# A change to a kernel

A Trainium2 kernel in raw Bass. Each change is traced through the code before it is run; then its result is given, and at the end why.

## The inputs

From the reference program:

~~~python
D_MODEL = 1024
BATCH = 1
SEQ = 256
DEPTH = 1
HEAD_DIM = 64
NSA_HEADS = 8
NSA_GROUPS = 2
NSA_REP = NSA_HEADS // NSA_GROUPS
CMP_BLOCK = 32
CMP_STRIDE = 16
CMP_HIDDEN = 256
SEL_BLOCK = 64
SEL_TOPK = 16
NSA_WINDOW = 512
NSA_QBLOCK = 128
SWA_HEADS = 8
SWA_KV_HEADS = 2
SWA_REP = SWA_HEADS // SWA_KV_HEADS
SWA_WINDOW = 128
SWA_QBLOCK = 128
D_FF = 4 * D_MODEL
NUM_BUCKETS = 32
MAX_DISTANCE = 1024
N_BIAS_HEADS = NSA_HEADS + SWA_HEADS
RMS_EPS = 1e-6
NSA_Q_DIM = NSA_HEADS * HEAD_DIM
NSA_KV_DIM = NSA_GROUPS * HEAD_DIM
SWA_Q_DIM = SWA_HEADS * HEAD_DIM
SWA_KV_DIM = SWA_KV_HEADS * HEAD_DIM
IN_SIZES = (NSA_Q_DIM,) + (NSA_KV_DIM,) * 6 + (3 * NSA_HEADS, SWA_Q_DIM, SWA_KV_DIM, SWA_KV_DIM, D_MODEL, D_MODEL)
IN_DIM = int(sum(IN_SIZES))
IN_OFFSETS = tuple(int(o) for o in np.cumsum(IN_SIZES)[:-1])
EPS = 1e-6
POOL_WINDOWS = (2, 4, 8, 16)
POOL_GROUPS = 4
POOL_WIDTH = D_MODEL // 2
POOL_GROUP_DIM = POOL_WIDTH // POOL_GROUPS
DN_HEADS = 8
CONV_WIDTH = 4
def setup_inputs(seed=0):
    out = dict(first_inputs(seed))
    for name, value in second_inputs(seed + 1).items():
        if name != "x":
            out[name + "_2"] = value
    return out
def setup_inputs(seed=0):
    import zlib
    import numpy as np
    out = dict(_drawn_inputs(seed))
    spreads = {}
    factors = {'attn_sinks': 6.288, 'dn_norm_w_2': 4.043, 'ffn_norm_w_2': 2.957}
    for name, (base, spread) in spreads.items():
        noise = np.random.default_rng([zlib.crc32(name.encode()), seed]).standard_normal(out[name].shape)
        drawn = base * np.exp(spread * noise) if base else spread * noise
        out[name] = jnp.asarray(drawn.astype(out[name].dtype))
    for name, factor in factors.items():
        out[name] = (out[name] * factor).astype(out[name].dtype)
    return out
~~~

## The kernel

This version passes the check below. Parts that the changes do not touch are left out, as marked.

~~~python
import math
from contextlib import ExitStack
import concourse.bass as bass
import numpy as np
from concourse import mybir
P = 128
T = 256
D = 1024
KC = D // P
F32 = mybir.dt.float32
F32R = mybir.dt.float32r
BF16 = mybir.dt.bfloat16
# ... lines 13 to 18 left out
RAW = 4
OPEN = 2
SPLIT = 4
# ... lines 22 to 27 left out
DELTA_HEADS = (range(0, 3), range(3, 6), range(6, 8))
def second_order():
    made = [(n, h) for hs in DELTA_HEADS for n in "kqv" for h in hs]
# ... lines 31 to 42 left out
POOL_SCALE = 80
# ... lines 44 to 46 left out
class Queue:
# ... lines 48 to 51 left out
    def __call__(self, fn, *after):
        self.items.append((fn, after, self.sem, 1))
        self.count += 1
        return (self.sem, self.count)
    def dma(self, dst, src, sem, value, *after):
        self.items.append((lambda e: e.dma_start(dst, src), after, sem, 16))
        return (sem, value)
    def play(self, eng):
        passed = {}
        for fn, after, sem_up, up in self.items:
            need = {}
            for sem, value in flat(after):
                if passed.get(sem.name, 0) < value:
                    need[sem.name] = (sem, max(value, need.get(sem.name, (sem, 0))[1]))
            for name, (sem, value) in need.items():
# ... lines 67 to 69 left out
class DmaQueue:
# ... lines 71 to 74 left out
    def __call__(self, dst, src, sem, *after):
        self.items.append((dst, src, sem, after))
        self.sems[sem.name] = sem
        self.count[sem.name] = self.count.get(sem.name, 0) + 16
        return (sem, self.count[sem.name])
    def play(self, eng):
        passed = {}
        for dst, src, sem, after in self.items:
# ... lines 83 to 86 left out
            eng.dma_start(dst, src).then_inc(sem, 16)
# ... lines 88 to 99 left out
class Bank:
    def __init__(self, t):
        self.t = t
        self.free = None
IN_OFF = {"q_n": 0, "kc": 512, "vc": 640, "ks": 768, "vs": 896, "kw": 1024, "vw": 1152, "g_n": 1280,
# ... lines 105 to 109 left out
def v_cols():
    gates = [IN_OFF["g_n"] + (4 * g + r) * 3 + i for i in range(3) for r in range(4) for g in range(2)]
    return np.r_[IN_OFF["vs"]:IN_OFF["vs"] + 128, IN_OFF["vw"]:IN_OFF["vw"] + 128,
                 IN_OFF["v_s"]:IN_OFF["v_s"] + 128, np.array(gates)]
def piece_plan():
# ... lines 115 to 136 left out
    wide = cols("w_mlp_in", 0, 32)
    mlp = wide[0:3]
    for f in range(32):
        mlp += wide[f + 3:f + 4]
        mlp.append(("row", "w_mlp_out", f))
    add("mlp", mlp)
    add("second", [{"ba": ("ba",), "pool": ("pool",), "pup": ("pup", "w_pool_up_2", i)}.get(n) or cols("w_in_2", IN2_OFF.get(n, 0) + P * i, 1)[0]
# ... lines 144 to 148 left out
WIDTH = {"v": 2 * VCOLS, "ba": P, "pool": 4 * P}
def pack_piece(w, item):
    kind, name = item[0], item[-1] if len(item) < 3 else item[1]
    out = np.zeros((P, D), np.float32)
    if kind == "cols":
        out[:] = w[name][:, item[2]].reshape(KC, P, P).transpose(1, 0, 2).reshape(P, D)
# ... lines 155 to 157 left out
    elif kind == "up":
        rows = np.concatenate([head_cols(0, r) for r in range(4)])
        m = w[name][rows][:, 256 * item[2]:256 * item[2] + 256]
        out[:] = m.reshape(4, P, 256).transpose(1, 0, 2).reshape(P, D)
# ... lines 162 to 166 left out
    elif kind == "pup":
        m = w[name][:, 256 * item[2]:256 * item[2] + 256]
        out[:] = m.reshape(4, P, 256).transpose(1, 0, 2).reshape(P, D)
    elif kind == "row":
        out[:] = w[name][P * item[2]:P * item[2] + P]
    elif kind == "cmp":
        m = w[name][512 * item[2]:512 * item[2] + 512]
        out[:] = m.reshape(4, P, 256).transpose(1, 0, 2).reshape(P, D)
# ... lines 175 to 183 left out
def constants():
# ... lines 185 to 212 left out
    return {"cst": c, "oh": oh, "blocks": blocks, "share": share.reshape(1, 4 * T),
            "iota": np.broadcast_to(p.astype(np.float32), (1, P)).copy()}
def pack(w):
# ... lines 216 to 238 left out
    a["fnw"] = w["final_norm_w_2"].reshape(1, D)
    keys = np.stack([w["peer_keys_1_2"], w["peer_keys_2_2"]], axis=1)
    a["keys"] = np.ascontiguousarray(keys.reshape(16, P, P).transpose(2, 0, 1))
    a["down"] = np.ascontiguousarray(w["peer_down_2"].reshape(P, P, KC, P).transpose(0, 3, 2, 1)).reshape(P, P, D)
    a["uprow"] = w["peer_up_2"].reshape(P, P, D)
    return a
class Core:
    def __init__(self, nc, ctx):
        self.nc = nc
        self.ctx = ctx
        sem = self.sem
        self.pe = Queue(sem("s_pe"))
        self.act = Queue(sem("s_act"))
# ... lines 252 to 258 stand in the diff
        return self.ctx.enter_context(self.nc.semaphore(name))
    def mem(self, name, shape, dtype, at):
        size = int(np.prod(shape[1:])) * (2 if dtype == BF16 else 4)
        assert self.base + at + size <= self.end, (name, self.base + at + size - self.end)
        return self.nc.alloc_sbuf_tensor_at(name, list(shape), dtype, offset=self.base + at)
    def mm(self, out, lhsT, rhs, start, stop, *after):
        return self.pe(lambda e: e.matmul(out, lhsT, rhs, start=start, stop=stop, skip_group_check=True), *after)
    def mms(self, calls, *after):
        def run(e):
            for out, lhsT, rhs, start, stop in calls:
                last = e.matmul(out, lhsT, rhs, start=start, stop=stop, skip_group_check=True)
            return last
        return self.pe(run, *after)
    def transposes(self, calls, *after):
        def run(e):
            for out, src, ident in calls:
                last = e.transpose(out, src, ident)
            return last
        return self.pe(run, *after)
    def fn(self, out, src, func, *after, bias=None, scale=None, accum=None):
        kw = {}
        if bias is not None:
            kw["bias"] = bias
        if scale is not None:
            kw["scale"] = scale
        if accum is not None:
            kw["accum_out"] = accum
        return self.act(lambda e: e.activation(out, src, func, **kw), *after)
    @staticmethod
    def copy(q, out, src, *after):
        return q(lambda e: e.tensor_copy(out, src), *after)
# ... lines 290 to 293 left out
    def tt(q, out, a, b, op, *after):
        return q(lambda e: e.tensor_tensor(out, a, b, op), *after)
    @staticmethod
    def ts(q, out, a, s1, s2, op0, op1, *after):
        if op1 is None:
            return q(lambda e: e.tensor_scalar(out, a, s1, None, op0), *after)
        return q(lambda e: e.tensor_scalar(out, a, s1, s2, op0, op1), *after)
# ... lines 301 to 303 left out
    def reduce(self, out, src, op, *after):
        return self.dve(lambda e: e.tensor_reduce(out, src, AX, op), *after)
    def play(self):
        with self.nc.Block() as block:
            @block.sync
            def _(e):
                self.dma.play(e)
            @block.tensor
            def _(e):
                self.pe.play(e)
            @block.scalar
            def _(e):
                self.act.play(e)
            @block.vector
            def _(e):
                self.dve.play(e)
            @block.gpsimd
            def _(e):
                self.pool.play(e)
class Stream:
    def __init__(self, K, raw_at, split_at, srcs):
        self.K = K
        self.srcs = srcs
        self.raw = K.mem("raw", [P, RAW, D], F32, raw_at)
        self.hi = K.mem("whi", [P, SPLIT, D], F32R, split_at)
        self.lo = K.mem("wlo", [P, SPLIT, D], F32R, split_at + SPLIT * D * 4)
        self.sems = [K.sem(f"s_raw{i}") for i in range(RAW)]
        self.loaded = []
        self.parts = []
        self.used = []
        self.taken = 0
        self.rest = [K.dve]
    def width(self, n):
        return self.srcs[n].shape[-1]
    def load(self):
        n = len(self.loaded)
        w = self.width(n)
        raw_free = self.parts[n - RAW][1] if n >= RAW else None
        self.loaded.append(self.K.dma(self.raw[:, n % RAW, 0:w], self.srcs[n], self.sems[n % RAW], raw_free))
    def split(self):
        K, n = self.K, len(self.parts)
        w = self.width(n)
        raw, hi, lo = self.raw[:, n % RAW, 0:w], self.hi[:, n % SPLIT, 0:w], self.lo[:, n % SPLIT, 0:w]
        slot_free = self.used[n - SPLIT] if n >= SPLIT else None
        t_hi = K.fn(hi, raw, ACT.Copy, self.loaded[n], slot_free)
        t_lo = K.tt(self.rest[n % len(self.rest)], lo, raw, hi, ALU.subtract, t_hi)
        self.parts.append((t_hi, t_lo))
    def fetch(self):
        while len(self.loaded) < min(len(self.srcs), len(self.parts) + RAW):
            self.load()
    def ahead(self):
        while len(self.parts) < min(len(self.srcs), len(self.used) + SPLIT):
            self.fetch()
            self.split()
        self.fetch()
    def get(self):
        n = self.taken
        self.taken += 1
        w = self.width(n)
        return self.hi[:, n % SPLIT, 0:w], self.lo[:, n % SPLIT, 0:w], self.parts[n]
    def done(self, token):
        self.used.append(token)
def product(K, out, w, x, first, last, free):
    (w_hi, w_lo, (t_hi, t_lo)) = w
    n = len(x)
    token = None
    for k in range(n):
        hi, lo, t = x[k]
        token = K.mms([(out, w_hi[k], hi, first and k == 0, False), (out, w_hi[k], lo, False, False)],
                      t, t_hi, free if k == 0 else None)
    token = K.mms([(out, w_lo[k], x[k][0], False, last and k == n - 1) for k in range(n)], t_lo)
    return token
RAW_AT = 0
SPLIT_AT = RAW * D * 4
A_AT = SPLIT_AT + 2 * SPLIT * D * 4
CST_AT = A_AT + 2 * KC * T * 4
WORK = CST_AT + 4608
class Net(Core):
    def __init__(self, nc, ctx, ins, out, probe):
        super().__init__(nc, ctx)
        self.ins, self.out = ins, out
        self.show = probe or (lambda K, name, ap, *tokens: None)
        mem = self.mem
# ... lines 387 to 389 left out
        at = CST_AT
# ... lines 391 to 394 left out
        self.ones = mem("ones", [P, P], F32, at)
# ... lines 396 to 403 left out
        self.ones_set = self.fill(self.dve, self.ones[:], 1.0)
        wst = ins["wst"]
        srcs = [wst[i, :, 0:WIDTH.get(it[0], D)] for i, it in enumerate(self.order)]
        srcs += [ins["down"][b] for b in range(P)] + [ins["uprow"][b] for b in range(P)]
        self.stream = Stream(self, RAW_AT, SPLIT_AT, srcs)
        at = WORK + 123520
# ... lines 410 to 412 left out
        self.scale = mem("scale", [P, T], F32, WORK + 141664)
        self.nrm.append(self.scale)
        self.sq_free = [None] * 4
        self.un_free = [None] * 4
        self.ring = self.banks[0:2]
# ... lines 418 to 421 left out
    def squared(self, k, src, *ready):
        s = 1 + (k - 1) % 3 if k else 0
        return self.fn(self.sq[:, s, :], src, ACT.Square, *ready, self.sq_free[s])
    def square_sum(self, k, squares, bank, adder=None):
        s = 1 + (k - 1) % 3 if k else 0
        put = lambda s, start, *after: self.mm(bank.t[:, 0:T], self.ones[:], self.sq[:, s, :], start, k == KC - 1,
                                               self.ones_set, bank.free if start else None, *after)
        if adder is None:
# ... lines 430 to 439 left out
    def rsqrt_mean(self, bank, summed, old):
        mean, guess, t1, t2, scale = self.nrm
        m = self.ts(self.dve, mean[:], bank.t[:, 0:T], 1.0 / D, EPS, ALU.mult, ALU.add, summed)
        bank.free = m
# ... lines 444 to 446 left out
        return self.stt(self.dve, scale[:], t2[:], 1.5, guess[:], ALU.add, ALU.mult, b, old)
    def ready_table(self, after):
        self.fn(self.nrm[1][:, 0:1], self.ones[:, 0:1], ACT.Abs_reciprocal_sqrt, after, self.ones_set)
# ... lines 450 to 454 left out
    def column_scale(self, bank, scaled):
        end = self.mms([(bank.t[:, i:i + 1], self.scale[0:1, P * i:P * i + P], self.ones[0:1, 0:1], True, True)
                        for i in range(2)], scaled, bank.free)
        bank.free = self.copy(self.dve, self.col[:], bank.t[:, 0:2], end)
        return bank.free
    def split(self, hi, lo, src, *after):
        h = self.fn(hi, src, ACT.Copy, *after)
        l = self.tt(self.dve, lo, src, hi, ALU.subtract, h)
        return [h, l]
    def split_times(self, hi, lo, src, factor, *after):
        h = self.fn(hi, src, ACT.Copy, *after, scale=factor)
        l = self.stt(self.dve, lo, src, factor, hi, ALU.mult, ALU.subtract, h)
        return [h, l]
    def gained(self, k, gain, ready, old):
        hi, lo = self.u_hi[:, k, :], self.u_lo[:, k, :]
        t = self.split_times(hi, lo, self.hT[:, k, :], self.prm[:, gain + k:gain + k + 1], ready, self.prm_in, old)
        return (hi, lo, t)
# ... lines 472 to 475 left out
    def normed_parts(self, k, normed, old):
        hi, lo = self.u_hi[:, k, :], self.u_lo[:, k, :]
        t = self.un_free[k % 4] = self.split(hi, lo, self.un[:, k % 4, :], normed, old)
        return (hi, lo, t)
    def next_bank(self):
        bank = self.ring[self.turn % len(self.ring)]
        self.turn += 1
        return bank
    def pass_on(self):
        for _ in range(min(self.pace, len(self.late))):
            self.late.pop(0)()
    def col_piece(self, x):
        bank = self.next_bank()
        hi, lo, t = self.stream.get()
        cut = lambda a: [a[:, P * k:P * k + P] for k in range(KC)]
        end = product(self, bank.t[:, 0:T], (cut(hi), cut(lo), t), x, True, True, bank.free)
        self.stream.done(end)
        return bank, end
    def col_steps(self, x, lead=None):
        bank = self.next_bank()
        if lead is not None:
            lead(bank)
        hi, lo, (t_hi, t_lo) = self.stream.get()
# ... lines 499 to 504 left out
        need = [x[k][2] for k in range(KC)]
# ... lines 506 to 513 left out
    def opening(self, n, chunk, between):
        took = [(self.next_bank(), self.stream.get()) for _ in range(n)]
        x = []
        for k in range(KC):
            x.append(chunk(k))
            hi, lo, t = x[k]
# ... lines 520 to 527 left out
        for end in ends:
# ... lines 529 to 533 left out
    def first_mixer(self):
        pe, act, dve, pool = self.pe, self.act, self.dve, self.pool
        mem, ins, B, cst, prm, ident = self.mem, self.ins, self.banks, self.cst, self.prm, self.ident
        at = lambda x: WORK + x
# ... lines 538 to 544 left out
        XP = mem("XP", [P, 2, 16, 30], F32, at(57600))
# ... lines 546 to 583 left out
        got = {n: act.dma(dst, ins[n], self.sem("s_" + n), 16) for n, dst in (("oh", oh[:]), ("relb", relb[0:32, :]))}
# ... lines 585 to 596 left out
        for n, dst in (("cst", self.cst[:]), ("w2k", w2k[:]), ("w2v", w2v[:])):
            got[n] = self.dma(dst, ins[n], self.sem("s_" + n))
        got["sink"] = self.dma(nsink[:, 0, :], ins["sink"].to_broadcast([P, 8]), self.sem("s_sink"))
# ... lines 600 to 617 left out
        ready = {}
        scale = self.scale
        def compress_input(i):
# ... lines 621 to 629 left out
            for half in range(2):
                pos = prm[:, (POS_K, POS_V)[i] + 8 * half:(POS_K, POS_V)[i] + 8 * half + 8]
                dst = XP[:, i, 8 * half:8 * half + 8, :].rearrange("p o (g n) -> p o g n", g=2)
# ... lines 633 to 646 left out
        def values():
            ends = [None, None]
            for i in range(4):
                hi, lo, (t_hi, t_lo) = self.stream.get()
                for tile in range(2):
# ... lines 652 to 654 left out
                    for j in range(2):
                        k = 2 * i + j
                        x_hi, x_lo, _ = u[k]
# ... lines 658 to 701 left out
        def gate(j, k):
# ... lines 703 to 719 left out
        self.stream.rest = [pool]
        def rest():
# ... lines 722 to 733 left out
        def scores(i):
# ... lines 735 to 751 left out
            low = mn
            if br == 2:
                least = self.ts(dve, mk[:, h, :], mn[:, i, :], nsink[:, 1, h:h + 1], None, ALU.min, None, least, sink_neg)
                low, j = mk, h
# ... lines 756 to 781 left out
        def settle(i, br, h, bank, end):
            sums = [spent["exp", i + m] for m in range(4)]
# ... lines 784 to 793 left out
            dst = (oa if br < 2 else ob)[:].rearrange("p t (h d) -> p h t d", d=64)[:, h:h + 4, :, :]
# ... lines 795 to 797 left out
            else:
                part = tmp[:, h // 4, :]
# ... lines 800 to 802 left out
        def compressed():
# ... lines 804 to 807 left out
            src = bank.t[:, 0:128].rearrange("p (i j n) -> p i j n", i=2, j=2)
            a = self.ts(dve, hk[:], src[:, 0, :, 0:30], 0.5, None, ALU.mult, None, end)
            for j in range(2):
                for g in range(2):
                    dst = hv[:, j, :].rearrange("p (r g n) -> p r g n", r=4, g=2)[:, :, g, 0:15]
# ... lines 813 to 835 left out
            wide = lambda k: cm[:, :, k, :].unsqueeze(3).to_broadcast([P, 2, 8, 16])
# ... lines 837 to 855 left out
            for t in range(2):
                end = self.mm(bank.t[:], cT[:, t, :], VB[:], True, True, t_ready, vc_ready, bank.free)
                yield
                dst = oa[:, t, :].rearrange("p (h d) -> p h d", d=64)
                part = tmp[:, t, :].rearrange("p (h d) -> p h d", d=64)
# ... lines 861 to 866 left out
        def turn_out(j, bank):
            src = (oa, ob)[j // 4]
            need = [ready["oa", 0], ready["oa", 1]] if j < 4 else [ready["o", 2, 0], ready["o", 2, 4]]
# ... lines 870 to 904 left out
        self.stream.rest = [dve]
# ... lines 906 to 911 left out
        done = {}
        def raised(j, i, bank):
            hi, lo, t = self.stream.get()
# ... lines 915 to 920 left out
        def gated(j, k, bank, end, old):
            o = k % 2
            dst = yt[0][:, k, :] if j == 0 else yt[1][:, o, :]
# ... lines 924 to 951 left out
        _, firsts = self.opening(OPEN, lambda k: y_parts[k], lambda k: None)
# ... lines 953 to 968 left out
        B = self.banks
        scaled = self.rsqrt_mean(B[7], summed, None)
        self.stream.rest = [self.pool]
        self.stream.ahead()
        self.stream.rest = [self.dve]
# ... lines 974 to 992 left out
    def mlp(self, h_ready, begun, scaled):
        dve, B = self.dve, self.banks
        u, firsts = begun
        at = WORK + 8192
# ... lines 997 to 1002 left out
        used = {}
        parts = {}
# ... lines 1005 to 1012 left out
        def back(f, c, piece):
            hi, lo, t = piece
# ... lines 1015 to 1050 left out
    def second_mixer(self, h_ready, begun, scaled):
        pe, act, dve, pool = self.pe, self.act, self.dve, self.pool
        mem, ins, B, cst, prm, ident = self.mem, self.ins, self.banks, self.cst, self.prm, self.ident
        u, firsts = begun
        scale = self.scale
        at = lambda x: WORK + x
# ... lines 1057 to 1084 left out
        got = {}
        for n, dst in (("blocks", blocks[:]), ("share", share[:].rearrange("p g t -> p (g t)"))):
            src = ins[n] if n == "blocks" else ins[n].to_broadcast([P, 4 * T])
            got[n] = act.dma(dst, src, self.sem("s_" + n), 16, h_ready)
        par = tab["par"]
        got["alog"] = act.dma(par[:, 0:8], ins["alog"].to_broadcast([P, 8]), self.sem("s_alog"), 16, h_ready)
        got["dtb"] = act.dma(par[:, 8:16], ins["dtb"].to_broadcast([P, 8]), self.sem("s_dtb"), 16, h_ready)
        two = lambda n: tab[n][:].rearrange("p (t h) -> p t h", t=2)
        made, ready = {}, {}
        waiting, summed, sqc_free = [], [], [None] * 2
        norms = lambda n: tab[n][:].rearrange("p (h j t) -> p h j t", j=2, t=2)
        def logits():
            hi, lo, t = self.stream.get()
# ... lines 1098 to 1123 left out
        def convolve(n, h, bank, end):
# ... lines 1125 to 1133 left out
            def first():
# ... lines 1135 to 1141 left out
            def square():
                made["sq", n, h] = self.fn(sqc[:, s, :], y, ACT.Square, made[n, h], sqc_free[s])
                waiting.append((n, h, s, self.pieces))
# ... lines 1145 to 1148 left out
        def scales(g):
            hs = DELTA_HEADS[g]
            part = lambda n: tab[n][:, 4 * hs.start:4 * hs.stop]
# ... lines 1152 to 1192 left out
        def pooled(g):
# ... lines 1194 to 1196 left out
            src = xp[:, g, :]
            for n in range(g + 1):
                w = 1 << n
                dst = win[:, n % 2, :]
                a = self.tt(pool, dst[:, 16:], src[:, 16:], src[:, 16 - w:16 + T - w], ALU.add, a, pads,
                            ready.get("pl_done"))
                src = dst
# ... lines 1204 to 1208 left out
        def pool_map():
            hi, lo, (t_hi, t_lo) = self.stream.get()
            for g in range(4):
# ... lines 1212 to 1216 left out
                factor = prm[:, POOL_SCALE + g:POOL_SCALE + g + 1]
# ... lines 1218 to 1221 left out
        def pool_up(i):
            bank = self.next_bank()
            hi, lo, (t_hi, t_lo) = self.stream.get()
            for o in range(2):
                dst = bank.t[:, T * o:T * o + T]
# ... lines 1227 to 1250 left out
        def gate(j, k):
# ... lines 1252 to 1285 left out
        self.stream.rest = [pool]
# ... lines 1287 to 1303 left out
        self.stream.rest = [dve, pool]
        def rest():
# ... lines 1306 to 1332 left out
        spread = lambda ap: ap.unsqueeze(2).to_broadcast([P, 2, P])
        def delta(h, lane):
# ... lines 1335 to 1339 left out
            both = lambda a: a.unsqueeze(1).to_broadcast([P, 2, P])
            low, upp = both(cst[:, C_LOW:C_LOW + P]), both(cst[:, C_UPP:C_UPP + P])
# ... lines 1342 to 1412 left out
            o.append(self.fn(oraw[:, 1, h, :], q2(p1, 0), ACT.Copy, end))
            p1.free = o[1]
            ssq.append(self.fn(t["spare"][:, 1, :], oraw[:, 1, h, :], ACT.Square, o[1], accum=two("os")[:, 1, h:h + 1]))
# ... lines 1416 to 1418 left out
        def heads():
            lanes = [lane(i) for i in range(3)]
            todo = list(range(8))
            live = [None] * 3
            able = lambda g: ("rqk", g) in ready and all((n, h) in made for n in "kqv" for h in DELTA_HEADS[g])
            steps = 0
            while todo or any(live):
                steps += 1
                busy = sum(l is not None for l in live)
                self.group = (GROUPS if todo else LAST_GROUPS)[busy]
                for i in range(3):
                    if live[i] is None and todo and steps > STAGGER * i and able([todo[0] in hs for hs in DELTA_HEADS].index(True)):
                        live[i] = delta(todo.pop(0), lanes[i])
                    if live[i] is not None:
                        if next(live[i], live) is live:
# ... lines 1434 to 1439 left out
        on = mem("on", [P, 2, 2, P], F32, at(24576))
        od = mem("od", [P, 2, T], F32, at(26624))
        d_parts, on_free, od_free = [None] * 8, [None] * 2, [None] * 2
        def out_norm(hs):
            part = lambda n: two(n)[:, :, hs.start:hs.stop]
            rq = norms("r")[:, hs.start:hs.stop, 1, :].rearrange("p h t -> p t h")
            a = self.tt(dve, part("o1"), rq, rq, ALU.mult, [ready["rqk", g] for g in range(3) if DELTA_HEADS[g].start in hs])
            a = self.tt(dve, part("o1"), part("o1"), part("os"), ALU.mult, a, [ready["ssq", h] for h in hs])
            a = self.ts(dve, part("o1"), part("o1"), 1.0 / P, EPS, ALU.mult, ALU.add, a)
            yield
            a = self.rsqrt_small(part("o3"), part("o1"), part("o2"), part("os"), part("sp"), a)
            f = self.stt(dve, part("of"), part("o3"), 0.5, rq, ALU.mult, ALU.mult, a)
            yield
            for h in hs:
                s = h % 2
                ready["on", h] = [self.fn(on[:, s, i, :], oraw[:, i, h, :], ACT.Copy, ready["o", h], f, on_free[s],
# ... lines 1456 to 1470 left out
        def branch():
            early, turn = None, 0
            for _ in heads():
                yield
                if early is None and all(("ssq", h) in ready for h in range(6)):
                    early = out_norm(range(6))
                if early is not None:
                    turn += 1
                    if turn % EARLY == 0:
                        next(early, None)
            for _ in early:
                yield
            yield from out_norm(range(6, 8))
        alternate(branch(), rest())
# ... lines 1485 to 1492 left out
        for end in ends:
            self.stream.done(end)
        for k in range(KC):
# ... lines 1496 to 1503 left out
            y_parts.append((self.u_hi[:, k, :], self.u_lo[:, k, :], t))
        self.ring = [B[0], B[1], B[6]]
        h = []
        _, firsts = self.opening(OPEN, lambda k: y_parts[k], lambda k: None)
        self.stream.rest = [dve]
        for k in range(KC):
            bank, end = firsts[k] if k < OPEN else self.col_piece(y_parts)
            bank.free = self.tt(dve, self.hT[:, k, :], self.hT[:, k, :], bank.t[:, 0:T], ALU.add, end, h_ready[k])
            h.append(bank.free)
# ... lines 1513 to 1519 left out
    def experts(self, h_ready, summed, x_read):
        pe, act, dve, pool = self.pe, self.act, self.dve, self.pool
        mem, ins, B, cst, prm, ident = self.mem, self.ins, self.banks, self.cst, self.prm, self.ident
        scaled = self.rsqrt_mean(B[3], summed, None)
        at = lambda x: WORK + x
# ... lines 1525 to 1531 left out
        idx = mem("idx", [P, 2, 8, 2, 16], U32, at(c + 2048))
        idf = mem("idf", [P, 2, 8, 2, 16], F32, at(c + 4096))
        cut = mem("cut", [P, 2, P], F32, at(c + 6144))
        cand = mem("cand", [P, 2, 256], F32, at(c + 7168))
        top = mem("top", [P, 2, 8, 16], F32, at(c + 9216))
        pos = mem("pos", [P, 2, P], U32, at(c + 10240))
        ab = mem("ab", [P, 2, 2, P], U32, at(c + 11264))
        abf = mem("abf", [P, 2, 2, P], F32, at(c + 13312))
        eq = mem("eq", [P, 8, 16, 16], F32, at(c + 15360))
        ch = mem("ch", [P, 2, 3, P], F32, at(c + 23552))
# ... lines 1542 to 1551 stand in the diff
        y = lambda i, f: B[4 + 2 * i + f]
        for i in range(2):
            for f in range(2):
                kept = self.mms([(y(i, f).t[:, P * j:P * j + P], self.hT[:, 4 * f + j, P * i:P * i + P], ident, j == 0,
                                  False) for j in range(4)], [h_ready[4 * f + j] for j in range(4)], y(i, f).free)
        scored = {}
        qp_free = [None] * 4
        made = {}
        def query(n, bank, end):
            s = n % 4
            bank.free = made[n] = self.fn(qp[:, s, :], bank.t[:, 0:T], ACT.Copy, end, qp_free[s])
        def score(n):
            s, h, half = n % 4, n // 2, n % 2
            sb = B[2 + h % 2]
            end = self.mms([(sb.t[:, P * (2 * half + i):P * (2 * half + i) + P], qp[:, s, P * i:P * i + P],
                             keys[:, n, :], True, True) for i in range(2)], made[n], got["keys"],
                           sb.free if half == 0 else None)
            qp_free[s] = end
            if half == 1:
                sb.free = scored[h] = self.fn(sc[:, h, :, :], sb.t[:].rearrange("p (a k) -> p a k", a=4), ACT.Copy, end)
        ready = {}
        def best(i, h):
            got_v = []
            for half in range(2):
                s, v, x, w = sc[:, h, 2 * half + i, :], val[:, i, h, half, :], idx[:, i, h, half, :], cut[:, half, :]
                got_v.append((s, v, x, w))
            t = [dve(lambda e, s=s, v=v: e.max(v[:, 0:8], s), scored[h]) for s, v, x, w in got_v]
            t = [dve(lambda e, s=s, v=v, w=w: e.match_replace(w, v[:, 0:8], s, -3.0e38), t[j], ready.get("cut"))
# ... lines 1580 to 1587 left out
            b = self.tt(dve, grid, got_v[0][1].unsqueeze(2).to_broadcast([P, 16, 16]),
                        got_v[1][1].unsqueeze(1).to_broadcast([P, 16, 16]), ALU.add, t, ready.get("cand"))
# ... lines 1590 to 1596 left out
            a.append(dve(lambda e: e.max_index(x[:, 8:16], v[:, 8:16], c1), b))
# ... lines 1598 to 1600 left out
        def decode():
            need = [ready["best", i, h] for i in range(2) for h in range(8)]
            wide = lambda t: t.unsqueeze(2).to_broadcast([P, 8, 16])
            heads = lambda i: ch[:, i, 2, :].rearrange("p (h k) -> p h k", h=8)
            a = [self.tt(dve, heads(i), top[:, i, :, :], wide(top[:, i, :, 0]), ALU.subtract, need) for i in range(2)]
            yield
            e = self.fn(ch[:, :, 2, :], ch[:, :, 2, :], ACT.Exp, a)
            s0 = self.ts(dve, ab[:, :, 0, :], pos[:], 4, None, ALU.logical_shift_right, None, need)
            s1 = self.ts(dve, ab[:, :, 1, :], pos[:], 15, None, ALU.bitwise_and, None)
            f = [self.copy(dve, abf[:], ab[:], s0, s1), self.copy(dve, idf[:], idx[:], need)]
            yield
            g = []
            for i in range(2):
                b = self.reduce(ssum[:, i, 0, :], heads(i), ALU.add, e)
                b = dve(lambda e, i=i: e.reciprocal(ssum[:, i, 1, :], ssum[:, i, 0, :]), b)
                g.append(self.tt(dve, heads(i), heads(i), wide(ssum[:, i, 1, :]), ALU.mult, b))
            yield
            parts = [(i, j, q) for i in range(2) for j in range(2) for q in range(4)]
            turn = [None] * len(parts)
            mul = {}
            for n in range(len(parts) + 2):
                if n < len(parts):
                    i, j, q = parts[n]
                    hs = slice(2 * q, 2 * q + 2)
                    one = eq[:, 2 * (n % 4):2 * (n % 4) + 2, :, :]
                    place = abf[:, i, j, 32 * q:32 * q + 32].rearrange("p (h k) -> p h k", h=2)
                    a = self.tt(dve, one, iota[:, 0:16].unsqueeze(1).unsqueeze(1).to_broadcast([P, 2, 16, 16]),
                                place.unsqueeze(3).to_broadcast([P, 2, 16, 16]), ALU.is_equal, f, got["iota"],
                                turn[n - 4] if n >= 4 else None)
                    mul[n] = self.tt(pool, one, one, idf[:, i, hs, j, :].unsqueeze(2).to_broadcast([P, 2, 16, 16]),
                                     ALU.mult, a)
                if n >= 2:
                    i, j, q = parts[n - 2]
                    dst = ch[:, i, j, 32 * q:32 * q + 32].rearrange("p (h k) -> p h k", h=2)
                    m = (n - 2) % 4
                    turn[n - 2] = self.reduce(dst, eq[:, 2 * m:2 * m + 2, :, :], ALU.add, mul[n - 2])
# ... lines 1637 to 1648 stand in the diff
                for i in range(2):
                    yield from best(i, h)
            made["all"] = True
            yield from decode()
        self.ring = B[0:3]
        norms = {}
        def chunk(k):
            for j in (0, 1) if k == 0 else range(k + 1, min(k + 2, KC)):
                norms[j] = self.normed(j, G_FFN2, h_ready[j], scaled)
# ... lines 1658 to 1661 left out
        picks = choose()
        for n in range(16):
            bank, end = firsts[n] if n < OPEN else self.col_piece(u)
            query(n, bank, end)
            self.stream.ahead()
            if n >= 3:
                score(n - 2)
            elif n == 2:
                score(0)
            if n >= 6:
                next(picks)
# ... lines 1673 to 1713 stand in the diff
            if n < T:
                t.append(self.fn(GW[:, b, n:], bank.t[:, n:T], ACT.Gelu, end, kept, ready.get(("pairs", 1))))
            if n:
                s = b % 2
                a = self.fn(act_h[:, s, 0:n], bank.t[:, 0:n], ACT.Gelu, end, half_free[s])
                half_free[s] = self.tt(dve, GW[:, b, 0:n], GW[:, b, 0:n], act_h[:, s, 0:n], ALU.mult, a, state["gates"])
                t += [a, half_free[s]]
# ... lines 1721 to 1736 stand in the diff
            next(picks, None)
            if "all" in made:
                self.stream.rest = [dve]
            assert ("pairs", 1) in ready or b < LATE - 1
            if first is not None and n < 64 and n <= (b - first) * 64 // (P - 1 - first):
                gates(n)
                n += 1
        assert n == 64
        w_free = [None] * 8
        w_ready = {}
        def weigh(b):
            s = b % 4
            w_ready[b] = self.split(self.u_hi[:, s, :], self.u_lo[:, s, :], GW[:, b, :], hit[b], state["gates"],
                                    w_free[s], end)
        for b in range(3):
            weigh(b)
        self.stream.ahead()
        def back(b, i, piece):
            hi, lo, (t_hi, t_lo) = piece
            s, tk, last = b % 4, slice(P * i, P * i + P), b == P - 1
            x_hi, x_lo = self.u_hi[:, s, tk], self.u_lo[:, s, tk]
            calls, late = [], []
            for f in range(2):
                w = slice(512 * f, 512 * f + 512)
                o = y(i, f).t[:]
                calls += [(o, x_hi, hi[:, w], False, False), (o, x_lo, hi[:, w], False, False)]
                late.append((o, x_hi, lo[:, w], False, last))
            self.mms(calls, t_hi, w_ready[b])
            return self.mms(late, t_lo)
        for b in range(P - 2):
            piece = self.stream.get()
# ... lines 1768 to 1770 left out
            self.stream.done(end)
# ... lines 1772 to 1774 left out
        fnw = mem("fnw_s", [P, D], F32, at(0))
        fin = mem("fin", [P, 2, D], F32, at(4096))
        fs = mem("fs", [P, 2, 8], F32, at(12288))
        junk = mem("junk", [P, 2, 512], F32, at(14336))
        w_in = act.dma(fnw[:], ins["fnw"].to_broadcast([P, D]), self.sem("s_fnw"), 16, w_ready[P - 1])
        o_dram = self.out.rearrange("a (t p) d -> (a t) p d", p=P)
        pieces = [self.stream.get() for _ in range(2)]
        for i in range(2):
# ... lines 1783 to 1790 left out
            b = self.ts(dve, k(2), k(2), 1.0 / D, EPS, ALU.mult, ALU.add, b)
            r = self.rsqrt_small(k(6), k(2), k(3), k(4), k(5), b)
            out = [self.ts(dve, fin[:, i, halves[0]], fin[:, i, halves[0]], k(6), None, ALU.mult, None, r, m[0])]
            if i == 0:
                out.append(self.ts(dve, fin[:, i, halves[1]], fin[:, i, halves[1]], k(6), None, ALU.mult, None, r, m[1]))
            else:
                out.append(self.fn(fin[:, i, halves[1]], fin[:, i, halves[1]], ACT.Copy, r, m[1], scale=k(6)))
            for f in range(2):
                self.dma(o_dram[i][:, halves[f]], fin[:, i, halves[f]], self.sem(f"s_out{i}{f}"), out[f])
def run(g):
    while True:
        try:
            next(g)
        except StopIteration as stop:
            return stop.value
def alternate(a, b):
    live = [a, b]
    while live:
        for g in list(live):
            if next(g, live) is live:
                live.remove(g)
def build(nc, ins, out, probe=None):
    with ExitStack() as ctx:
        K = Net(nc, ctx, ins, out, probe)
        state = K.first_block()
        state = K.second_mixer(*state)
        K.experts(*state)
        K.play()
def kernel(**inputs):
# ... lines 1820 to 1823 left out
    ins = {k: nc.dram_tensor(f"in_{k}_dram", a.shape, mybir.dt.from_np(a.dtype), kind="ExternalInput").ap()
           for k, a in arrays.items()}
    out = nc.dram_tensor("out_0_dram", (1, T, D), F32, kind="ExternalOutput").ap()
# ... lines 1827 to 1829 left out
~~~

## The check

Each version is built for the chip and then run in the instruction-level simulator with its race detector on. The run must end, and the outputs must be finite and agree with the reference within bounds. A version can fail by a data race, a semaphore race, a deadlock, NaN or inf, wrong values, a read of memory that it has not written, or a refusal by the build. The simulator fills memory that was never written with NaN and refuses most reads of bytes that still belong to an earlier tile.

## Change 1, to the kernel above

~~~diff
--- before.py
+++ after.py
@@ -252,7 +252,9 @@
         self.dve = Queue(sem("s_dve"))
         self.pool = Queue(sem("s_pool"))
         self.dma = DmaQueue()
-        self.banks = [Bank(ctx.enter_context(nc.psum_tensor(f"ps{i}", [P, 512], F32))) for i in range(8)]
+        ps = [ctx.enter_context(nc.psum_tensor(f"ps{i}", [P, 1024 if i == 2 else 512], F32)) for i in (0, 1, 2, 4, 5, 6, 7)]
+        self.wide = ps[2][:]
+        self.banks = [Bank(t) for t in ps[0:2] + [self.wide[:, 0:512], self.wide[:, 512:]] + ps[3:]]
         self.base = -(-nc.sbuf_base // 32) * 32
         self.end = nc.sbuf_usable_end
     def sem(self, name):
@@ -1542,10 +1544,14 @@
         ssum = mem("ssum", [P, 2, 2, 8], F32, at(c + 26624 - 0))
         assert c + 26624 + 128 <= 131072, c
         c = 131072
-        chT = mem("chT", [P, 2, 3, P], F32, at(c))
-        one1 = mem("one1", [P, 4, P], F32, at(c + 3072))
-        one2 = mem("one2", [P, 8, P], F32, at(c + 5120))
-        act_h = mem("act_h", [P, 2, T], F32, at(c + 9216))
+        one1 = mem("one1", [P, 4, 2, P], F32R, at(c))
+        one2 = mem("one2", [P, 4, P], F32R, at(c + 4096))
+        plain = mem("plain", [P, 4, P], BF16, at(c + 6144))
+        act_h = mem("act_h", [P, 2, T], F32, at(c + 7168))
+        gate = mem("gate", [P, 2, 2, P], F32, at(c + 9216))
+        both = mem("both", [P, P, 4], F32, CST_AT + 512)
+        pairT = mem("pairT", [P, 2, 2, P], BF16, CST_AT + 2560)
+        iota_b = mem("iota_b", [P, P], BF16, CST_AT + 3584)
         iota = mem("iota_s", [P, P], F32, CST_AT + 4096)
         got = {"iota": act.dma(iota[:], ins["iota"].to_broadcast([P, P]), self.sem("s_iota"), 16),
                "keys": act.dma(keys[:], ins["keys"], self.sem("s_keys"), 16, h_ready)}
@@ -1637,12 +1643,20 @@
                 yield
             yield
             yield
+            x_made = [x[2] for x in u]
+            got_g = []
             for i in range(2):
                 bank = B[2 + i]
                 end = self.transposes([(bank.t[:, P * j:P * j + P], ch[:, i, j, :], ident) for j in range(3)], turn, g,
                                       bank.free)
-                bank.free = ready["pairs", i] = self.fn(chT[:, i, :, :], bank.t[:, 0:384].rearrange("p (a t) -> p a t",
-                                                                                                   a=3), ACT.Copy, end)
+                wide = bank.t[:, 0:384].rearrange("p (a t) -> p a t", a=3)
+                a = self.fn(gate[:, 0, i, :], wide[:, 2, :], ACT.Copy, end)
+                bank.free = ready["pairs", i] = self.fn(pairT[:, i, :, :], wide[:, 0:2, :], ACT.Copy, x_made)
+                got_g.append(a)
+            rounded = one1[:, 0, :, :]
+            a = self.fn(rounded, gate[:, 0, :, :], ACT.Copy, got_g)
+            ready["gates"] = self.tt(dve, gate[:, 1, :, :], gate[:, 0, :, :], rounded, ALU.subtract, a)
+            ready["iota"] = self.copy(dve, iota_b[:], iota[:], got["iota"], x_made)
             yield
         def choose():
             for h in range(8):
@@ -1673,41 +1687,52 @@
         score(14)
         score(15)
         state = {"tokens": 0, "blocks": 0}
+        sums = Bank(self.wide)
         hit = {}
         one_free = {}
         half_free = [None] * 2
+        def ones(q, out, n, j, *after):
+            numbers = pairT[:, n // 32, j, 4 * n % P:4 * n % P + 4]
+            return self.tt(q, out, iota_b[:].unsqueeze(1).to_broadcast([P, 4, P]),
+                           numbers.unsqueeze(2).to_broadcast([P, 4, P]), ALU.is_equal, ready["pairs", 1], ready["iota"],
+                           *after)
         def block_ones(n):
+            plain_ready[n] = ones(pool, plain[:], n, 0, gated.get(n - 1))
+        def gate_ones(n):
+            out = []
             for m in range(4):
-                t = (4 * n + m) % P
-                one1_ready[m] = self.ts(pool, one1[:, m, :], iota[:], chT[:, n // 32, 0, t:t + 1], None, ALU.is_equal,
-                                        None, ready["pairs", 1], one_free.get(4 * n + m - 4))
+                t = 4 * n % P + m
+                for part in range(2):
+                    factor = gate[:, part, n // 32, t:t + 1]
+                    out.append(self.fn(one1[:, m, part, :], plain[:, m, :], ACT.Copy, plain_ready[n], ready["gates"],
+                                       one_free.get(n - 1), scale=factor))
+            gated[n] = out
         def row_ones(n):
-            for m in range(4 * n, 4 * n + 4):
-                i, t = m // P, m % P
-                one2_ready[m] = self.ts(dve, one2[:, m % 8, :], iota[:], chT[:, i, 1, t:t + 1], chT[:, i, 2, t:t + 1],
-                                        ALU.is_equal, ALU.mult, ready["pairs", 1], one_free.get(m - 8))
+            one2_ready[n] = ones(pool, one2[:], n, 1, one_free.get(n - 1))
         def gates(n):
-            bank = B[2 + n % 2]
-            for m in range(4):
-                end = one_free[4 * n + m] = self.mm(bank.t[:, P * m:P * m + P], one2[:, (4 * n + m) % 8, :],
-                                                    one1[:, m, :], True, True, one1_ready[m], one2_ready[4 * n + m],
-                                                    bank.free if m == 0 else None)
+            end = self.mms([(sums.t[:, T * m:T * m + T], one2[:, m, :], one1[:, m, :, :].rearrange("p q b -> p (q b)"),
+                             True, True) for m in range(4)], gated[n], one2_ready[n], sums.free)
+            one_free[n] = end
             done = state["blocks"]
-            src = bank.t[:].rearrange("p (t b) -> p b t", t=4)
+            src = sums.t.rearrange("p (t q b) -> p q b t", t=4, q=2)
             dst = GW[:, :, 4 * n:4 * n + 4]
-            out = []
+            low = self.fn(both[:], src[:, 1, :, :], ACT.Copy, end, state.get("both"))
+            a, out = [], []
             if done:
-                out.append(self.tt(dve, dst[:, 0:done, :], src[:, 0:done, :], dst[:, 0:done, :], ALU.mult, end,
+                a.append(self.tt(dve, both[:, 0:done, :], src[:, 0, 0:done, :], both[:, 0:done, :], ALU.add, low))
+            if done < P:
+                out.append(self.tt(dve, dst[:, done:, :], src[:, 0, done:, :], both[:, done:, :], ALU.add, low))
+            sums.free = a + out
+            if done:
+                out.append(self.tt(dve, dst[:, 0:done, :], both[:, 0:done, :], dst[:, 0:done, :], ALU.mult, a,
                                    hit[done - 1]))
-            if done < P:
-                out.append(self.fn(dst[:, done:, :], src[:, done:, :], ACT.Copy, end, list(out)))
-            bank.free = out
-            state["gates"] = out
+            state["gates"] = state["both"] = out
             state["tokens"] = 4 * n + 4
             if n + 1 < 64:
-                block_ones(n + 1)
+                row_ones(n + 1)
+                gate_ones(n + 1)
             if n + 2 < 64:
-                row_ones(n + 2)
+                block_ones(n + 2)
         def activate(b, bank, end):
             n = state["tokens"]
             t = []
@@ -1721,16 +1746,18 @@
             bank.free = t
             hit[b] = t
             state["blocks"] = b + 1
-        one1_ready, one2_ready = {}, {}
+        plain_ready, gated, one2_ready = {}, {}, {}
         n = first = None
         self.stream.rest = [dve, pool]
         for b in range(P):
             bank, end = self.col_piece(u)
             if first is None and ("pairs", 1) in ready:
                 first, n = b, 0
+                sums.free = [B[2].free, B[3].free]
                 block_ones(0)
                 row_ones(0)
-                row_ones(1)
+                gate_ones(0)
+                block_ones(1)
             activate(b, bank, end)
             if b < P - 1:
                 self.stream.ahead()
~~~

### Trace

1. The hunks, in order.
 - `Core.__init__`: seven PSUM tensors replace eight. `ps2` has 1024 columns, `self.wide` is its AP, and banks 2 and 3 become its halves.
 - `experts` memory: `chT` goes. `one1`, `one2`, `plain`, `act_h` and `gate` are laid out from `c`; `both`, `pairT` and `iota_b` go into the constants area.
 - `decode`: gates go to `gate` in fp32, numbers to `pairT` in bf16. A remainder `gate[:, 1]` and an `iota_b` copy are added.
 - Helpers: `ones`, `block_ones`, `gate_ones`, `row_ones` and `gates` are rewritten around `sums`.
 - Main loop: new dictionaries, `sums.free`, and a new start order.

2. PSUM. The index tuple is (0,1,2,4,5,6,7), so `ps[0:2] + [half, half] + ps[3:]` gives 2+2+4 = 8 banks in order. The sizes are 7 × 2 KiB, with 2 KiB more for `ps2`, which fills the 16 KiB. `ps2` starts at 4096 bytes, so its halves are real banks. `.t` of banks 2 and 3 is now an AP; printed uses only slice or rearrange it (`sb.t[:].rearrange`, `bank.t[:, 0:384]`), which an AP takes.

3. SBUF from `c = 131072`. `one1` is 4·2·128·4 = 4096 bytes, `one2` 2048 (to 6144), `plain` 1024 (to 7168), `act_h` 2048 (to 9216), `gate` 2048 (to 11264). The old end was 9216+2048 = 11264 too. In the constants area `both` takes 512..2560, `pairT` 2560..3584, `iota_b` 3584..3840, and `iota_s` begins at 4096. Nothing new overlaps among them.

4. Does a new buffer overwrite something still read? `scale` lies at WORK+141664, which is `c`+10592, inside `gate[:, 1]`. Its late readers are the `normed` calls. The gate writes wait on transposes of `ch`, which need `turn` and `g`, hence every `best`, hence `scored`, hence query products over all eight chunks of `u`. Each chunk comes from `normed`. So all readers come before the gate writes, and the same chain covers the scratch under `one1` and `one2`.

5. The constants area: `pairT` and `iota_b` wait on `x_made`, the split tokens of all `u`, behind the last printed `prm[...]` gains. `both` is first written by `low`, which waits on `end`, which waits on `gated[0]` and so on `("pairs", 1)`. Is `ident` harmed? The other layout lines (391 to 394 and 396 to 403) are left out. `both` starts at 512, which leaves 128 fp32 columns in front, and it is written after the last transposes. `pairT[:, 0]` precedes tile 1's transposes, so it would matter only if `ident` lay at 2560; nothing printed says so.

6. `decode` waits. `pairT`'s copy reads PSUM but names only `x_made`. The copy in front of it on the Scalar queue waited on `end`, and that wait passed in the same stream, so the read follows the transposes. The name `wide` is rebound from lambda to AP; its last call as a lambda, in the `g` loop, is earlier. `rounded` borrows `one1[:, 0]`, the subtract waits on `a`, and `gate_ones(0)` waits on `ready["gates"]`, so the borrowed bytes are free before reuse. All three `ready` keys are set with no yield between, so the main loop cannot see `("pairs", 1)` without the others.

7. Values and operand rules. Numbers 0..127 are exact in bf16. `numbers = pairT[:, n // 32, j, 4 * n % P : +4]`: n = 0 gives tile 0, tokens 0..3; n = 31 gives 124..127; n = 32 gives tile 1, tokens 0..3; n = 63 gives tile 1, 124..127. Both inputs of `is_equal` are [P,4,P] in SBUF on gpsimd, which reads no PSUM here. A gpsimd tensor_tensor (`mul`) and a gpsimd `is_equal` (the old tensor_scalar) both ran; the Trainium skill does not say that this op is refused in the two-tensor form. Gpsimd F32R output also ran (`stream.rest = [pool]` writes `lo`). `factor` is an fp32 [P,1] scale, as in `split_times`.

8. Matmul: `lhsT` is the row indicator, `rhs` [P,256] is (part, block). Part 0 rounds `gate[:, 0]` to F32R and part 1 carries the remainder, so the sum restores nearly fp32. Outputs are columns 0, 256, 512, 768, each 1 KiB: m = 0,1 in bank 2, m = 2,3 in bank 3. None crosses a bank. Do four `start=True` flags hurt? The Trainium skill's PSUM page says that the first-matmul flag clears bits, not data, and no group here accumulates further, so the sums survive.

9. Reading `src[:, 1, :, :]` is [P,128,4] over two banks; the skill's advanced page allows one instruction to read several banks. Scalar reads first, Vector after `low`. Vector's add has one PSUM input, within the PSUM page's limit. The next `mms` waits on `sums.free = a + out`, which are behind `low`. So no two engines meet in banks 2 or 3. The first `sums.free` holds the two `pairs` copies, the last reads of those banks, and gate copies come earlier on that queue.

10. Slot reuse by hand. Start: `block_ones(0)`, `row_ones(0)`, `gate_ones(0)`, `block_ones(1)` after `gated[0]`. `gates(0)` sets `one_free[0]`, then `row_ones(1)` and `gate_ones(1)` wait on it, and `block_ones(2)` waits on `gated[1]`. At n = 30 the pattern is 31, 31, 32. At n = 62 it makes 63 and 63 and no block 64; n = 63 makes nothing. `plain`, `one1` and `one2` are each single and each rewrite waits on its reader. Every token named was issued earlier in program order, so no cycle of waits forms.

11. `both`: `low` waits on `state["both"]`, the previous `out`, which holds the reads of both parts. `a` writes 0:done and the multiply waits on `a`, so Vector's own read-after-write is guarded by a semaphore. `done` is at least 1, since `activate` precedes `gates`, so `a` is never empty; with done = 128 `out` holds only the multiply. The multiply also waits on `hit[done - 1]` for the gelu.

12. `GW`: blocks from `done` on are now written by Vector. `activate` multiplies them after `state["gates"]`, and `weigh` waits on that too. The tail that held `ch`, `idf` and the rest is behind `("pairs", 1)` through `low`. `act_h` at its new place is first written when tokens exist, hence after step 4's chain.

13. Weighing: no fault was found. The riskiest new access is `both` and `pairT` over the constants, closed for the gains by `x_made`; the hidden layout and gpsimd's `is_equal` remain the doubts. The forecast is that the version should pass.

Verdict before the run: it passes the check (chance of passing: 78 in 100).

### Result

The version was refused by the build.

~~~text
AssertionError: tensor_tensor on nc.gpsimd: is_equal with in0 dt.bfloat16, in1 dt.bfloat16 and out dt.bfloat16 has no Pool-engine datapath: with a floating-point out the Pool engine runs only pow, or add, subtract and mult on floating-point inputs (neuron-cc: NCC_IBIR766 "the Pool engine only supports pow/add/subtract/mult for float TensorTensor", or NCC_IXCG966 / NCC_IXCG083 when in0 is a 32- or 64-bit integer); use nc.vector.tensor_tensor
  line 322, in play: @block.gpsimd
  line 324, in _: self.pool.play(e)
  line 69, in play: fn(eng).then_inc(sem_up, up)
  line 297, in <lambda>: return q(lambda e: e.tensor_tensor(out, a, b, op), *after)
~~~

## Trying a fix

The message refuses a gpsimd `tensor_tensor` with `is_equal`, both inputs and the out bfloat16: with a floating-point out the Pool engine runs only pow, or add, subtract and mult. In `ones` the inputs are `iota_b` and `pairT`, both BF16, and the BF16 out is `plain`, so the call is `block_ones(0)`, which passes `pool`. The change set this off by replacing the `tensor_scalar` comparison with `ones(pool, plain[:], ...)`. `row_ones` makes the same slip with an F32R out and would be refused next. The `mul` products on `pool` are float mult and allowed. A repair can move both comparisons to an engine that has the operation. The message names `nc.vector`, and passing `dve` at the two calls keeps the four-token form and every wait.

~~~diff
--- before.py
+++ after.py
@@ -1698,5 +1698,5 @@
                            *after)
         def block_ones(n):
-            plain_ready[n] = ones(pool, plain[:], n, 0, gated.get(n - 1))
+            plain_ready[n] = ones(dve, plain[:], n, 0, gated.get(n - 1))
         def gate_ones(n):
             out = []
@@ -1709,5 +1709,5 @@
             gated[n] = out
         def row_ones(n):
-            one2_ready[n] = ones(pool, one2[:], n, 1, one_free.get(n - 1))
+            one2_ready[n] = ones(dve, one2[:], n, 1, one_free.get(n - 1))
         def gates(n):
             end = self.mms([(sums.t[:, T * m:T * m + T], one2[:, m, :], one1[:, m, :, :].rearrange("p q b -> p (q b)"),
~~~

Both comparisons leave gpsimd, so the refused form is gone. Their tokens become Vector counts, and consumers take whatever token is returned. Each wait still names work issued earlier in program order, so the longer Vector queue closes no cycle. No buffer moves. The traceback stands in the gpsimd block, after tensor, scalar and vector were played, so most new instructions were already accepted. What remains is the hidden constants layout under `both` and `pairT`, and a race not yet seen. Chance of passing: 82 in 100.

The patched version passed the check.

The run confirms the move: both comparisons build on Vector, and the version, which was not run on a chip, passes. That `row_ones` "would be refused next" was never run. The patch cures the fault. It gives up Pool as the place for both comparisons, so they queue behind Vector's other work; before the change only the row comparison ran there. A Pool tensor_scalar per token in `block_ones`, as before the change, is another place to mend, untried.

## Why change 1 failed

The rule comes from the build: a Pool-engine tensor_tensor with a floating-point out has a short list of operations, and a comparison is not one of them. Before the change `block_ones` also compared on Pool, but through `self.ts(pool, ..., ALU.is_equal, ...)`, a tensor_scalar with a pointer scalar, which this rule does not cover. `row_ones` compared on Vector.

On a chip. The build refuses this version, so no program exists and nothing reaches a chip.

The trace in hindsight. Step 7 went wrong: it closed the question of the two-tensor form on an absence and on evidence that did not fit. `mul` in `decode` is a Pool tensor_tensor, but with `ALU.mult`; the Pool split of `lo` uses `ALU.subtract`; the old `is_equal` on Pool was a tensor_scalar. The printed Pool tensor_tensor ops of the passing kernel are add, subtract and mult, while the printed two-tensor `is_equal` in `decode` runs on `dve`. That contrast marked the new pair of instruction and op as untested. Step 13 named the doubt and still forecast a pass.

Step 4 is loose: `scale` is 1024 bytes from `c`+10592, so it ends at `c`+11616, and only 672 bytes lie in `gate[:, 1]`, which ends at `c`+11264. Its ordering argument is unaffected, and the patched version passed with that layout.

To carry over. When a change turns a Pool tensor_scalar into a tensor_tensor, check the op with the out dtype for that exact form: per the message, a Pool tensor_tensor with a floating-point out runs only pow, or add, subtract and mult on floating-point inputs, so a two-tensor `is_equal` with such an out belongs on Vector. The Pool tensor_scalar `is_equal` of the passing kernel is not touched by this.
